# Padded row pitch for the X, Y and hidden operand buffers, with the SBUF map moved to make room

A Trainium2 kernel in raw Bass, reviewed for correctness before it was run.

## The reference

~~~python
import jax
import jax.numpy as jnp
from jax import lax
import numpy as np
D_MODEL = 2048
BATCH = 1
SEQ = 256
DEPTH = 1
CHUNK = 64
MEM_LEN = 256
FOX_HEADS = 8
FOX_HEAD_DIM = 128
FOX_WIDTH = FOX_HEADS * FOX_HEAD_DIM
LRU_WIDTH = 1024
LRU_BLOCKS = 8
LRU_BLOCK_DIM = LRU_WIDTH // LRU_BLOCKS
LRU_CONV = 4
LRU_C = 8.0
MEM_HEADS = 4
MEM_HEAD_DIM = 256
MEM_WIDTH = MEM_HEADS * MEM_HEAD_DIM
N_BRANCH = 3
BRANCH_WIDTH = 1024
FFN_HIDDEN = 5632
FFN_CONV = 3
Q_BLOCK = 128
EPS = 1e-6
IN_COLS = 3 * FOX_WIDTH + FOX_HEADS + 2 * LRU_WIDTH + MEM_WIDTH + N_BRANCH * D_MODEL
kernel_name = 'fox_rglru_mem_gated_hybrid'
def rmsnorm(x, g):
    xf = x.astype(jnp.float32)
    y = xf * lax.rsqrt(jnp.mean(xf * xf, axis=-1, keepdims=True) + EPS)
    return (y * g.astype(jnp.float32)).astype(x.dtype)
def causal_depthwise_conv(x, w, b):
    k_width = w.shape[0]
    y = lax.conv_general_dilated(
        x, w[:, None, :].astype(x.dtype), window_strides=(1,),
        padding=[(k_width - 1, 0)], dimension_numbers=('NWC', 'WIO', 'NWC'),
        feature_group_count=x.shape[-1])
    return y + b.astype(x.dtype)
def forgetting_attention(q, k, v, log_f):
    b, h, s, d = q.shape
    n_blocks = s // Q_BLOCK
    c = jnp.cumsum(log_f, axis=-1)
    scale = d ** -0.5
    q_blocks = q.reshape(b, h, n_blocks, Q_BLOCK, d).transpose(2, 0, 1, 3, 4)
    c_blocks = c.reshape(b, h, n_blocks, Q_BLOCK).transpose(2, 0, 1, 3)
    key_pos = jnp.arange(s)
    def block(args):
        q_i, c_i, i = args
        logits = jnp.einsum('bhqd,bhkd->bhqk', q_i, k, preferred_element_type=jnp.float32) * scale
        logits = logits + c_i[..., None] - c[:, :, None, :]
        query_pos = i * Q_BLOCK + jnp.arange(Q_BLOCK)
        mask = key_pos[None, :] <= query_pos[:, None]
        p = jax.nn.softmax(jnp.where(mask, logits, -jnp.inf), axis=-1)
        return jnp.einsum('bhqk,bhkd->bhqd', p.astype(v.dtype), v)
    out = lax.map(block, (q_blocks, c_blocks, jnp.arange(n_blocks)))
    return out.transpose(1, 0, 3, 2, 4).reshape(b, s, h * d)
def rg_lru(x, w_a, b_a, w_x, b_x, lam):
    b, s, w = x.shape
    xb = x.reshape(b, s, LRU_BLOCKS, LRU_BLOCK_DIM)
    r = jax.nn.sigmoid(jnp.einsum('bsni,nij->bsnj', xb, w_a) + b_a).reshape(b, s, w)
    i_gate = jax.nn.sigmoid(jnp.einsum('bsni,nij->bsnj', xb, w_x) + b_x).reshape(b, s, w)
    log_a = LRU_C * r.astype(jnp.float32) * jax.nn.log_sigmoid(lam.astype(jnp.float32))
    a = jnp.exp(log_a)
    u = jnp.sqrt(-jnp.expm1(2.0 * log_a)) * (i_gate * x).astype(jnp.float32)
    def combine(left, right):
        a_l, h_l = left
        a_r, h_r = right
        return a_l * a_r, a_r * h_l + h_r
    _, hs = lax.associative_scan(combine, (a, u), axis=1)
    return hs.astype(x.dtype)
def memory_attention(q, k, v):
    b, s, h, d = q.shape
    logits = jnp.einsum('bshd,bmhd->bhsm', q, k, preferred_element_type=jnp.float32) * (d ** -0.5)
    p = jax.nn.softmax(logits, axis=-1)
    out = jnp.einsum('bhsm,bmhd->bshd', p.astype(v.dtype), v)
    return out.reshape(b, s, h * d)
def hybrid_layer(x, mem, g_mix, w_in, b_f, g_q_fox, g_k_fox, w_lru_conv, b_lru_conv,
                 w_rg_a, b_rg_a, w_rg_x, b_rg_x, lru_lambda, g_mem, w_mem_kv, g_q_mem,
                 g_k_mem, b_gate, w_branch, w_out, g_ffn, w_ffn_up, w_ffn_conv,
                 b_ffn_conv, w_ffn_down):
    b, s, _ = x.shape
    h = rmsnorm(x, g_mix)
    proj = h @ w_in
    cuts = np.cumsum([FOX_WIDTH, FOX_WIDTH, FOX_WIDTH, FOX_HEADS,
                      LRU_WIDTH, LRU_WIDTH, MEM_WIDTH]).tolist()
    fq, fk, fv, ff, lx, lg, mq, gate_logits = jnp.split(proj, cuts, axis=-1)
    q = rmsnorm(fq.reshape(b, s, FOX_HEADS, FOX_HEAD_DIM), g_q_fox).transpose(0, 2, 1, 3)
    k = rmsnorm(fk.reshape(b, s, FOX_HEADS, FOX_HEAD_DIM), g_k_fox).transpose(0, 2, 1, 3)
    v = fv.reshape(b, s, FOX_HEADS, FOX_HEAD_DIM).transpose(0, 2, 1, 3)
    log_f = jax.nn.log_sigmoid(ff.astype(jnp.float32) + b_f.astype(jnp.float32)).transpose(0, 2, 1)
    y_fox = forgetting_attention(q, k, v, log_f)
    xr = causal_depthwise_conv(lx, w_lru_conv, b_lru_conv)
    y_lru = rg_lru(xr, w_rg_a, b_rg_a, w_rg_x, b_rg_x, lru_lambda) * jax.nn.gelu(lg)
    m = mem.shape[1]
    mk, mv = jnp.split(rmsnorm(mem, g_mem) @ w_mem_kv, 2, axis=-1)
    qm = rmsnorm(mq.reshape(b, s, MEM_HEADS, MEM_HEAD_DIM), g_q_mem)
    km = rmsnorm(mk.reshape(b, m, MEM_HEADS, MEM_HEAD_DIM), g_k_mem)
    vm = mv.reshape(b, m, MEM_HEADS, MEM_HEAD_DIM)
    y_mem = memory_attention(qm, km, vm)
    branches = jnp.stack([y_fox, y_lru, y_mem], axis=2)
    y_d = jnp.einsum('bsnc,ncd->bsnd', branches, w_branch)
    gates = jax.nn.sigmoid(gate_logits.reshape(b, s, N_BRANCH, D_MODEL) + b_gate)
    merged = jnp.sum(gates * y_d, axis=2)
    x = x + merged @ w_out
    up = causal_depthwise_conv(rmsnorm(x, g_ffn) @ w_ffn_up, w_ffn_conv, b_ffn_conv)
    u_act, u_val = jnp.split(up, 2, axis=-1)
    return x + (jax.nn.gelu(u_act) * u_val) @ w_ffn_down
def setup_inputs(seed: int = 0) -> dict:
    key = jax.random.key(seed)
    ks = jax.random.split(key, 26)
    L = DEPTH
    f32 = jnp.float32
    def nrm(k, shape, fan_in):
        return jax.random.normal(k, shape, f32) * (fan_in ** -0.5)
    def gain(k, shape):
        return 1.0 + 0.02 * jax.random.normal(k, shape, f32)
    def bias(k, shape):
        return 0.01 * jax.random.normal(k, shape, f32)
    a_c = jax.random.uniform(ks[13], (L, LRU_WIDTH), f32, minval=0.9, maxval=0.999)
    sig = a_c ** (1.0 / LRU_C)
    lru_lambda = jnp.log(sig) - jnp.log1p(-sig)
    return {
        'x': jax.random.normal(ks[0], (BATCH, SEQ, D_MODEL), f32),
        'mem': jax.random.normal(ks[1], (BATCH, MEM_LEN, D_MODEL), f32),
        'g_mix': gain(ks[2], (L, D_MODEL)),
        'w_in': nrm(ks[3], (L, D_MODEL, IN_COLS), D_MODEL),
        'b_f': jax.random.uniform(ks[4], (L, FOX_HEADS), f32, minval=1.0, maxval=6.0),
        'g_q_fox': gain(ks[5], (L, FOX_HEAD_DIM)),
        'g_k_fox': gain(ks[6], (L, FOX_HEAD_DIM)),
        'w_lru_conv': nrm(ks[7], (L, LRU_CONV, LRU_WIDTH), LRU_CONV),
        'b_lru_conv': bias(ks[8], (L, LRU_WIDTH)),
        'w_rg_a': nrm(ks[9], (L, LRU_BLOCKS, LRU_BLOCK_DIM, LRU_BLOCK_DIM), LRU_BLOCK_DIM),
        'b_rg_a': bias(ks[10], (L, LRU_BLOCKS, LRU_BLOCK_DIM)),
        'w_rg_x': nrm(ks[11], (L, LRU_BLOCKS, LRU_BLOCK_DIM, LRU_BLOCK_DIM), LRU_BLOCK_DIM),
        'b_rg_x': bias(ks[12], (L, LRU_BLOCKS, LRU_BLOCK_DIM)),
        'lru_lambda': lru_lambda,
        'g_mem': gain(ks[14], (L, D_MODEL)),
        'w_mem_kv': nrm(ks[15], (L, D_MODEL, 2 * MEM_WIDTH), D_MODEL),
        'g_q_mem': gain(ks[16], (L, MEM_HEAD_DIM)),
        'g_k_mem': gain(ks[17], (L, MEM_HEAD_DIM)),
        'b_gate': bias(ks[18], (L, N_BRANCH, D_MODEL)),
        'w_branch': nrm(ks[19], (L, N_BRANCH, BRANCH_WIDTH, D_MODEL), BRANCH_WIDTH),
        'w_out': nrm(ks[20], (L, D_MODEL, D_MODEL), D_MODEL),
        'g_ffn': gain(ks[21], (L, D_MODEL)),
        'w_ffn_up': nrm(ks[22], (L, D_MODEL, 2 * FFN_HIDDEN), D_MODEL),
        'w_ffn_conv': nrm(ks[23], (L, FFN_CONV, 2 * FFN_HIDDEN), FFN_CONV),
        'b_ffn_conv': bias(ks[24], (L, 2 * FFN_HIDDEN)),
        'w_ffn_down': nrm(ks[25], (L, FFN_HIDDEN, D_MODEL), FFN_HIDDEN),
    }
def reference(x, mem, g_mix, w_in, b_f, g_q_fox, g_k_fox, w_lru_conv, b_lru_conv,
              w_rg_a, b_rg_a, w_rg_x, b_rg_x, lru_lambda, g_mem, w_mem_kv, g_q_mem,
              g_k_mem, b_gate, w_branch, w_out, g_ffn, w_ffn_up, w_ffn_conv,
              b_ffn_conv, w_ffn_down):
    for l in range(DEPTH):
        x = hybrid_layer(
            x, mem, g_mix[l], w_in[l], b_f[l], g_q_fox[l], g_k_fox[l], w_lru_conv[l],
            b_lru_conv[l], w_rg_a[l], b_rg_a[l], w_rg_x[l], b_rg_x[l], lru_lambda[l],
            g_mem[l], w_mem_kv[l], g_q_mem[l], g_k_mem[l], b_gate[l], w_branch[l],
            w_out[l], g_ffn[l], w_ffn_up[l], w_ffn_conv[l], b_ffn_conv[l], w_ffn_down[l])
    return x
_drawn_inputs = setup_inputs
def setup_inputs(seed=0):
    import zlib
    import numpy as np
    out = dict(_drawn_inputs(seed))
    spreads = {}
    factors = {'g_mix': 6.025,
     'g_q_fox': 8.0,
     'g_k_fox': 8.0,
     'b_lru_conv': 4.009,
     'b_rg_a': 50.786,
     'b_rg_x': 40.59,
     'g_mem': 8.0,
     'g_q_mem': 8.0,
     'g_k_mem': 8.0,
     'b_gate': 31.368,
     'g_ffn': 12.454,
     'b_ffn_conv': 25.305}
    for name, (base, spread) in spreads.items():
        noise = np.random.default_rng([zlib.crc32(name.encode()), seed]).standard_normal(out[name].shape)
        drawn = base * np.exp(spread * noise) if base else spread * noise
        out[name] = jnp.asarray(drawn.astype(out[name].dtype))
    for name, factor in factors.items():
        out[name] = (out[name] * factor).astype(out[name].dtype)
    return out
~~~

## The kernel before

This version passed the check below.

Parts that the change does not touch are left out, as marked.

~~~python
from contextlib import ExitStack
import numpy as np
import concourse.bass as bass
from concourse import mybir
ALU = mybir.AluOpType
ACT = mybir.ActivationFunctionType
F32 = mybir.dt.float32
F32R = mybir.dt.float32r
AX_X = mybir.AxisListType.X
P = 128
T = 256
D = 2048
KT = D // P
BW = 1024
BT = BW // P
FFN = 5632
FT = FFN // P
EPS = 1e-6
UK, UC = 4, 256
SLOTS = 4
GELU_C, GELU_S = 0.044715, float(np.sqrt(2.0 / np.pi))
MASKED = -1e30
HR = 40
CW = P + T
COL_Q, COL_K, COL_V, COL_FF = 0, BW, 2 * BW, 3 * BW
COL_LX = 3 * BW + 8
COL_LG, COL_MQ, COL_GATE = COL_LX + BW, COL_LX + 2 * BW, COL_LX + 3 * BW
PHASES = [("mv", 1, 2, 8, 512), ("mk", 1, 2, 8, 512), ("mq", 1, 2, 8, 512), ("lru", 4, 2, 4, 256), ("v", 1, 2, 8, 512),
          ("kq", 1, 4, 8, 512)]
for _q in range(4):
    PHASES += [(f"gate{_q}", 3, 2, 4, 256), (f"branch{_q}", 3, 2, 2, 256)]
PHASES += [("out", 1, 4, KT // 2, 512), ("up", FT // 2, 2, 4, 256), ("down", 1, 4, FT // 2, 512)]
NG = {_name: _ng for _name, _, _ng, _, _ in PHASES}
WIDE = {_name for _name, _, _, _, _cols in PHASES if _cols == 512}
U0, G0 = {}, {}
GROUPS = []
_u = 0
for _name, _n, _ng, _per, _ in PHASES:
    U0[_name], G0[_name] = _u, len(GROUPS)
    for _i in range(_n):
        for _w in range(_ng):
            GROUPS.append((_name, _i, _w, (_ng * (_per - 1) + _w) if _name == "mv" else _u + _per - 1))
            _u += _per
U_ALL = _u
PAR = {}
_c = 0
for _name, _n in [("g_mem", KT), ("g_mix", KT), ("g_ffn", KT), ("b_gate", 3 * KT), ("w_fconv", 3 * 2 * FT),
                  ("b_fconv", 2 * FT), ("w_lconv", 4 * BT), ("b_lconv", BT), ("b_a", BT), ("b_x", BT),
                  ("lam", BT), ("g_q", 1), ("g_k", 1), ("g_qm", 2), ("g_km", 2), ("b_f", 1)]:
    PAR[_name] = _c
    _c += _n
N_PAR = _c
def _attention(masked):
    by_head = lambda *steps: [f"{step}{h}" for h in range(2) for step in steps]
    return {
        "pe": ["scores", "transposes", "values"],
        "act": by_head("exp") + ["weights_copied", "y_hi"],
        "dve": by_head(*(["masked"] if masked else []), "row_max") + by_head("row_inv", "weights") + ["y_lo"],
        "pool": [],
    }
NORMED = [("mk", 0), ("mk", 1), ("mq", 0), ("mq", 1), ("kq", 0), ("kq", 1), ("kq", 2), ("kq", 3)]
NORM_GROUP = [G0[_name] + _w for _name, _w in NORMED]
KINDS = [
    ("mem", 2, _attention(False)),
    ("lru", 4, {
        "pe": ["gates"],
        "act": ["gelu_square", "gate_tanh", "exps", "gelu_tanh", "root", "y_hi"],
        "dve": ["log_a", "ix", "decay_sq", "u", "scan", "gelu", "y", "y_lo"],
        "pool": ["gelu_poly", "gelu_cube", "a_sq"],
    }),
    ("decay", 1, {
        "pe": ["logits"],
        "act": ["exp", "ln"],
        "dve": ["x_low", "w_low", "z_high", "z", "abs", "one_plus", "is_one", "minus_one", "inverse", "ratio", "ratio1",
                "log1p", "log_f", "c", "bias0", "bias1"],
        "pool": [],
    }),
    ("fox", 4, _attention(True)),
]
LEN = {k: {e: len(s) for e, s in steps.items()} for k, _, steps in KINDS}
STEP = {k: {e: {n: j + 1 for j, n in enumerate(s)} for e, s in steps.items()} for k, _, steps in KINDS}
BASE, _sum = {}, {"pe": 0, "act": 0, "dve": 1, "pool": 0}
for _k, _n, _ in KINDS:
    BASE[_k] = dict(_sum)
    for _e in _sum:
        _sum[_e] += _n * LEN[_k][_e]
SIDE_ALL = dict(_sum)
def side_count(kind, m, engine, step):
    return m * LEN[kind][engine] + (BASE[kind][engine] + (STEP[kind][engine][step] if step else 0))
def at(const, i, coef):
    return const if i is None else i * coef + const
def hybrid_layer_kernel(nc, xT, x_rows, memT, first_data, par, shapes_const, w_units, w_ff, w_rg, out):
    with ExitStack() as ctx:
        KB = 1024
        SB0 = 16512
        TOP = 212856
        def sb(name, shape, offset, dt=F32):
            return nc.alloc_sbuf_tensor_at(name, shape, dt, offset=SB0 + int(offset))
        def sem(name):
            return ctx.enter_context(nc.semaphore(name))
        W = sb("W", [P, SLOTS, UK, 2, UC], 0, F32R)
        raw = sb("raw", [P, SLOTS, UK, UC], 32 * KB)
        def wide_before(g):
            return sum(name in WIDE for name, _, _, _ in GROUPS[:g])
        X = sb("X", [P, KT, 2, T], 48 * KB, F32R)
        xs = sb("xs", [P, KT, T], 80 * KB)
        x_tok = sb("x_tok", [P, 2, D], 80 * KB)
        Y = sb("Y", [P, 3, BT, 2, T], 96 * KB, F32R)
        M0, G_0, T0 = 144 * KB, 176 * KB, 192 * KB
        XM = sb("XM", [P, KT, 2, T], M0, F32R)
        merged = sb("merged", [P, KT, 2, T], M0, F32R)
        first_area = sb("mem_raw", [P, 24 * T], 94 * KB)
        mem_raw = first_area[:, 2 * T:18 * T].rearrange("p (k t) -> p k t", t=T)
        first_raw = [first_area[:, 16 * T:20 * T], first_area[:, 20 * T:24 * T], first_area[:, 0:4 * T]]
        unit_halves = [[first_area[:, o * T:(o + 2) * T].rearrange("p (k c) -> p k c", k=2) for o in offsets]
                       for offsets in ((18, 20), (22, 0))]
        def mem_slot(kt):
            return (kt + 14) % KT
        x_n = sb("x_n", [P, KT, T], 128 * KB)
        sq0 = {"mem": sb("sq_mem", [P, 4, UK, T], 64 * KB), "x": sb("sq_x", [P, 4, UK, T], 112 * KB)}
        sum1 = sb("sum1", [P, 2, T], G_0 + 12 * KB)
        rstd_x = sb("rstd_x", [P, 1, T], G_0 + 8 * KB)
        ff_raw = sb("ff_raw", [P, KT, 8], G_0 + 10 * KB)
        ff_w = sb("ff_w", [P, KT, HR], T0, F32R)
        mem_v = sb("mem_v", [P, 2, BW], G_0)
        def attention_buffers(tag, bases):
            return {n: sb(f"{tag}_{n}", shape, base) for (n, shape), base in zip(
                [("kT", [P, BT, T]), ("qT", [P, BT, T]), ("S", [P, 2, 2, T]), ("PT", [P, 2, 2, T])], bases)}
        att = {"mem": attention_buffers("mem", [(96 + o) * KB for o in (0, 8, 16, 20)]),
               "fox": attention_buffers("fox", [M0 + o * KB for o in (0, 8, 16, 20)])}
        causal = lambda t: t.rearrange("p h a t -> p h (a t)")[:, :, 0:CW]
        v_all = sb("v_all", [P, 2, BW], M0 + 24 * KB)
        normed = sb("normed", [P, 2, 2 * UC], G_0 + 12 * KB)
        square = {"mem": sb("mem_square", [P, 2, 2 * UC], 120 * KB), "fox": sb("fox_square", [P, 2, 2 * UC], 108 * KB)}
        lx_pad = sb("lx_pad", [P, 2, 3 + T], M0)
        _o = M0 + 2080
        lru = {}
        for n in ["lg", "rg", "xr", "ra", "a", "aa", "tn", "ix", "hs", "gg"]:
            shape = [P, 2, 2, P] if n == "rg" else [P, 2, T]
            lru[n] = sb(f"lru_{n}", shape, _o)
            _o += 2 * KB
        dec = {n: sb(f"dec_{n}", [8, T], G_0 + (12 + j) * KB) for j, n in enumerate(["z", "e", "u", "r"])}
        dec_l = sb("dec_l", [8, T], T0 + 2 * KB + 512)
        c_rows = nc.dram_tensor("c_rows", (8, T), F32, kind="Internal").ap()
        c_all = sb("c_all", [P, 8, T], 96 * KB)
        key_bias = sb("key_bias", [P, 8, CW], G_0)
        gates = sb("gates", [P, 3, 2, 2, T], G_0)
        acc = sb("acc", [P, 2, 2, T], G_0 + 12 * KB)
        yd = sb("yd", [P, 2, T], T0 + 64)
        sq2 = sb("sq2", [P, 2, 512], G_0)
        diag2 = sb("diag2", [P, 2, P], G_0 + 4 * KB)
        rstd2 = sb("rstd2", [P, T], T0 + 5 * KB)
        hidden = sb("hidden", [P, FT, 2, T], 96 * KB, F32R)
        up_pad = {w: sb(f"up_pad{w}", [P, 2, 2 + T], 184 * KB + w * 2080) for w in range(2)}
        up_c = {w: sb(f"up_c{w}", [P, 2, T], 184 * KB + 4160 + w * 2048) for w in range(2)}
        low = sb("low", [P, 2, 2, T], T0 + 6 * KB)
        next_free = [202 * KB]
        def const_sb(name, shape):
            t = sb(name, shape, next_free[0])
            next_free[0] += -(-4 * int(np.prod(shape[1:])) // 32) * 32
            return t
        par_sb = const_sb("par_sb", [P, N_PAR])
        ident = const_sb("ident", [P, P])
        rows_sel = const_sb("rows_sel", [P, 10])
        mask = const_sb("mask", [P, CW])
        ones = const_sb("ones", [P, P])
        half_bg = const_sb("half_bg", [P, 3 * KT])
        half_ba = const_sb("half_ba", [P, BT])
        half_bx = const_sb("half_bx", [P, BT])
        ls4 = const_sb("ls4", [P, BT])
        rstd_tok = const_sb("rstd_tok", [P, 2])
        head_ss = const_sb("head_ss", [P, 2, 4])
        head_rms = const_sb("head_rms", [P, 2, 4])
        mem_eps = const_sb("mem_eps", [P, 2])
        gk_s = const_sb("gk_s", [P, 1])
        gkm_s = const_sb("gkm_s", [P, 2])
        stat = const_sb("stat", [P, 3, 4])
        eps = const_sb("eps", [P, 4])
        ss2 = const_sb("ss2", [P, 2, 4])
        ss2_all = const_sb("ss2_all", [P, 2])
        lam_t = {n: sb(f"lam_{n}", [P, BT], G_0 + 11 * KB + 32 * j) for j, n in enumerate(["t", "e", "u", "m", "d", "l"])}
        assert next_free[0] <= TOP, next_free[0]
        psG = ctx.enter_context(nc.psum_tensor("psG", [P, 4, 512], F32))
        psM = ctx.enter_context(nc.psum_tensor("psM", [P, 4, 512], F32))
        raw_full = [sem(f"raw_full{s}") for s in range(SLOTS)]
        first_copied, first_hi, first_lo = sem("first_copied"), sem("first_hi"), sem("first_lo")
        first_in = [sem(f"first_in{c}") for c in range(3)]
        hi_done, lo_done = sem("hi_done"), sem("lo_done")
        pe_units = sem("pe_units")
        low_copied, evac_done = sem("low_copied"), sem("evac_done")
        side = {e: sem(f"side_{e}") for e in ("pe", "act", "dve", "pool")}
        mem_in = [sem(f"mem_in{c}") for c in range(4)]
        x_in = [sem(f"x_in{c}") for c in range(4)]
        gain_in, par_in, const_in, ff_in, rg_in = sem("gain_in"), sem("par_in"), sem("const_in"), sem("ff_in"), sem("rg_in")
        setup, ones_set, sum_step = sem("setup"), sem("ones_set"), {n: sem(f"sum_step_{n}") for n in ("mem", "x")}
        act_warm = sem("act_warm")
        sq_done = {n: sem(f"sq_done_{n}") for n in ("mem", "x")}
        summed = {n: sem(f"summed_{n}") for n in ("mem", "x")}
        mem_ss, mem_eps_set, mem_root, mem_rstd = sem("mem_ss"), sem("mem_eps_set"), sem("mem_root"), sem("mem_rstd")
        head_squares, head_root, head_inverse, turned, turned_out = \
            sem("head_squares"), sem("head_root"), sem("head_inverse"), sem("turned"), sem("turned_out")
        ss_done, rstd_done = sem("ss_done"), sem("rstd_done")
        x_scaled = sem("x_scaled")
        memX_hi, memX_lo, xX_hi, xX_lo = sem("memX_hi"), sem("memX_lo"), sem("xX_hi"), sem("xX_lo")
        ff_hi, ff_lo = sem("ff_hi"), sem("ff_lo")
        lam_act, lam_dve = sem("lam_act"), sem("lam_dve")
        c_out, c_in = sem("c_out"), sem("c_in")
        lru_conv0, lru_taps = sem("lru_conv0"), sem("lru_taps")
        gate_ready = sem("gate_ready")
        gated, acc_added, merged_hi, merged_lo = sem("gated"), sem("acc_added"), sem("merged_hi"), sem("merged_lo")
        x_tok_in = sem("x_tok_in")
        x2_turned, x2_sq, x2_sum, x2_diag, x2_ss, root_done = \
            sem("x2_turned"), sem("x2_sq"), sem("x2_sum"), sem("x2_diag"), sem("x2_ss"), sem("root_done")
        h2_hi, h2_lo, up_scaled = sem("h2_hi"), sem("h2_lo"), sem("up_scaled")
        conv0, tap1, tap0, gelu_done = sem("conv0"), sem("tap1"), sem("tap0"), sem("gelu_done")
        prod_done, hidden_hi, hidden_lo = sem("prod_done"), sem("hidden_hi"), sem("hidden_lo")
        first_half, out_done = sem("first_half"), sem("out_done")
        out_stored, last_stored = sem("out_stored"), sem("last_stored")
        def p1(name, j, n=1):
            return par_sb[:, bass.ds(j + PAR[name], n)]
        out_rows = out.rearrange("(t p) d -> p t d", p=P)
        def columns(w):
            return slice(w * 512, (w + 1) * 512)
        def turned_x2(k):
            return psM[:, 2 * (k // 4 % 2) + k % 4 // 2, k % 2 * T:(k % 2 + 1) * T]
        def is_zero(m):
            return isinstance(m, int) and m == 0
        def f32(ap):
            return ap.bitcast(F32)
        QUARTER0, QUARTER_UNITS = U0["gate0"], U0["gate1"] - U0["gate0"]
        QUARTER_GROUPS = G0["gate1"] - G0["gate0"]
        quarter_groups = {last + 4 - QUARTER0: (ph[:-1], i, w, g - G0["gate0"])
                          for g, (ph, i, w, last) in enumerate(GROUPS) if ph in ("gate0", "branch0")}
        block = ctx.enter_context(nc.Block())
        @block.sync
        def _(sp):
            def load(u):
                if u >= 2 + SLOTS:
                    sp.wait_ge(lo_done, u - 3)
                sp.dma_start(raw[:, u % SLOTS], w_units[u].rearrange("p (k c) -> p k c", k=UK)).then_inc(raw_full[u % SLOTS], 16)
            for c in range(3):
                sp.dma_start(first_raw[c], first_data[:, c]).then_inc(first_in[c], 16)
            def mem_tiles(c):
                sp.dma_start(mem_raw[:, 4 * c - 2:4 * c + 2], memT[:, 4 * c:4 * c + 4]).then_inc(mem_in[c], 16)
            load(2)
            mem_tiles(1)
            load(3)
            load(4)
            mem_tiles(2)
            load(5)
            load(6)
            mem_tiles(3)
            load(7)
            sp.dma_start(par_sb[:, KT:], par[:, KT:]).then_inc(par_in, 16)
            for c in range(4):
                load(8 + c)
                if c == 3:
                    sp.wait_ge(lo_done, 2)
                sp.dma_start(xs[:, 4 * c:4 * c + 4], xT[:, 4 * c:4 * c + 4]).then_inc(x_in[c], 16)
            sp.dma_start(rows_sel[:], shapes_const[:, P + CW:]).then_inc(const_in, 16)
            sp.dma_start(ident[:], shapes_const[:, 0:P]).then_inc(const_in, 16)
            sp.dma_start(mask[:], shapes_const[:, P:P + CW]).then_inc(const_in, 16)
            sp.dma_start(ff_raw[:], w_ff).then_inc(ff_in, 16)
            with sp.Fori(3, U_ALL // SLOTS) as i:
                for s in range(SLOTS):
                    sp.wait_ge(lo_done, i * SLOTS + (s - 3))
                    src = w_units[bass.ds(i * SLOTS + s, 1)].rearrange("a p (k c) -> p (a k) c", k=UK)
                    sp.dma_start(raw[:, s], src).then_inc(raw_full[s], 16)
            for t in range(2):
                sp.wait_ge(out_done, t + 1)
                sp.dma_start(out_rows[:, t, columns(3)], x_tok[:, t, columns(3)]).then_inc(last_stored, 16)
            sp.wait_ge(last_stored, 32)
        @block.tensor
        def _(pe):
            def mm(*a, **kw):
                return nc.tensor.matmul(*a, skip_group_check=True, **kw)
            def group(phase, i, w, operand, hooks, per=4, coef=8, ready=None,
                      before=(0, 0)):
                b = 2 * (w % 2)
                g = G0[phase] + w
                if i is not None or g >= 2:
                    pe.wait_ge(evac_done, at(g - 1, i, NG[phase]) + before[1])
                last = per * UK - 1
                for n in range(per):
                    u = U0[phase] + per * w + n
                    s = u % SLOTS
                    pe.wait_ge(lo_done, at(u + 1, i, coef) + before[0])
                    if ready is not None:
                        ready(n)
                    for k in range(UK):
                        kt = n * UK + k
                        x_hl = operand(kt)
                        halves = [slice(t * P, t * P + P) for t in range(2)]
                        for t, ts in enumerate(halves):
                            mm(psG[:, b + t, :], W[:, s, k, 0, ts], x_hl, start=kt == 0, stop=False)
                        for t, ts in enumerate(halves):
                            ins = mm(psG[:, b + t, T:], W[:, s, k, 1, ts], x_hl[:, 0], start=False, stop=kt == last)
                    ins.then_inc(pe_units, 1)
                    if per * w + n in hooks:
                        hooks[per * w + n]()
            def wide_unit(u, n, per, b, operand):
                s = u % SLOTS
                for k in range(2):
                    kt = 2 * n + k
                    x_hl = operand(kt)
                    for x_part, w_part in ((0, 0), (0, 1), (1, 0)):
                        if u < 2 and x_part == 0:
                            if w_part == 0:
                                pe.wait_ge(memX_hi, k + 1)
                                pe.wait_ge(hi_done, u + 1) if k else pe.wait_ge(first_hi if u else first_copied, 1)
                            else:
                                pe.wait_ge(first_lo if k == 0 else lo_done, u + 1)
                        if x_part == 1 and operand is m_op and u < 16:
                            pe.wait_ge(memX_lo, kt + 1)
                        for t in range(2):
                            ins = mm(psG[:, b + t, :], x_hl[:, x_part, t * P:t * P + P], W[:, s, 2 * k:2 * k + 2, w_part],
                                     start=kt == 0 and x_part + w_part == 0, stop=kt == 2 * per - 1 and x_part == 1)
                ins.then_inc(pe_units, 1)
            def wide_group(phase, w, operand, hooks, ready=None, per=8, units=None):
                g = G0[phase] + w
                pe.wait_ge(evac_done, g - 1)
                for n in range(units or per):
                    u = U0[phase] + per * w + n
                    pe.wait_ge(lo_done, u + 1)
                    if ready is not None:
                        ready(n)
                    wide_unit(u, n, per, 2 * (w % 2), operand)
                    if n in hooks:
                        hooks[n]()
            def side_waits(**need):
                for e, v in need.items():
                    if not is_zero(v):
                        pe.wait_ge(side[e], v)
            def done(ins):
                ins.then_inc(side["pe"], 1)
            def turn(j, **banks_free):
# ... lines 337 to 350 left out
            def attention_hooks(kind, m):
                A = att[kind]
# ... lines 353 to 409 left out
            def decay_hooks():
                def logits():
                    side_waits(dve=side_count("decay", 0, "dve", None), act=side_count("decay", 0, "act", None))
                    pe.wait_ge(ff_lo, 1)
                    for kt in range(KT):
                        ins = mm(psM[0:HR, 0, :], ff_w[:, kt], X[:, kt], start=kt == 0, stop=kt == KT - 1)
                    done(ins)
                return {1: logits}
# ... lines 418 to 470 left out
            def turn_x2(w):
                def hook():
# ... lines 473 to 475 left out
                    for d in range(4):
                        for t in range(2):
                            k = 4 * w + d
                            ins = nc.tensor.transpose(turned_x2(k)[:, t * P:(t + 1) * P], x_tok[:, t, k * P:(k + 1) * P], ident[:])
                    ins.then_inc(x2_turned, 1)
                return hook
# ... lines 482 to 491 left out
            plain("up", None, {0: turn_x2(3), 3: x2_sums}, ready=lambda n: pe.wait_ge(h2_lo, n + 1))
            with pe.Fori(1, FT // 2) as i:
                plain("up", i, {})
            hidden_op = lambda kt: hidden[:, kt]
            per = FT // 2
            wide_group("down", 0, hidden_op, {}, ready=lambda n: pe.wait_ge(hidden_lo, n + 1), per=per)
            for w in range(1, 4):
# ... lines 499 to 501 left out
            for t in range(2):
                for k in range(2):
                    x_hl = hidden_op(FT - 2 + k)
                    for x_part, w_part in ((0, 0), (0, 1), (1, 0)):
                        ins = mm(psG[:, 2 + t, :], x_hl[:, x_part, t * P:t * P + P], W[:, s, 2 * k:2 * k + 2, w_part],
# ... lines 507 to 523 left out
        def _(act):
# ... lines 525 to 530 left out
            def copy_low(g, last, i=None, coef=8, groups=2):
# ... lines 532 to 534 left out
                b = 2 * (g % 2)
                nc.scalar.activation(low[:, g % 2], psG[:, b:b + 2, T:], ACT.Copy).then_inc(low_copied, 1)
            def wait(**need):
                for e, v in need.items():
# ... lines 539 to 578 left out
            def exp(kind, m):
                A = att[kind]
# ... lines 581 to 591 left out
            def weights_copied(kind, m):
                A = att[kind]
# ... lines 594 to 610 left out
            L = lru
            def conv0_(kind, m):
# ... lines 613 to 615 left out
                for b in range(2):
                    ins = nc.scalar.activation(L["xr"][:, b], lx_pad[:, b, 3:], ACT.Identity,
                                               bias=p1("b_lconv", m * 2 + b), scale=p1("w_lconv", m * 2 + (3 * BT + b)))
                ins.then_inc(lru_conv0, 1)
            def gelu_square(kind, m):
# ... lines 621 to 656 left out
            def gained_hi(dst, src, gain, tiles):
                for k in tiles:
                    ins = nc.scalar.activation(dst[:, k, 0, :], src[:, k], ACT.Copy, scale=p1(gain, k))
                return ins
            act.dma_start(par_sb[:, 0:KT], par[:, 0:KT]).then_inc(gain_in, 16)
            act.wait_ge(ones_set, 1)
            nc.scalar.activation(stat[:, 0, 0:1], ones[:, 0:1], ACT.Copy).then_inc(act_warm, 1)
# ... lines 664 to 680 left out
            def start_steps(u):
# ... lines 682 to 694 left out
                if 13 <= u < 17:
                    c = u - 13
                    act.wait_ge(x_in[c], 16)
                    nc.scalar.activation(sq0["x"][:, c], xs[:, 4 * c:4 * c + 4], ACT.Square).then_inc(sq_done["x"], 1)
                if u == 33:
                    act.wait_ge(ff_in, 16)
# ... lines 701 to 740 left out
            def quarter(q, first=False):
                for k in range(4, QUARTER_UNITS + 4):
# ... lines 743 to 750 left out
                    if group and kind == "gate":
                        act.wait_ge(evac_done, at(G0["gate0"] + n + 1, q, QUARTER_GROUPS))
                        for t in range(2):
                            ins = nc.scalar.activation(gates[:, i, w, t], gates[:, i, w, t], ACT.Tanh, scale=0.5,
                                                       bias=half_bg[:, bass.ds(q * 4 + (i * KT + 2 * w + t), 1)])
                        ins.then_inc(gate_ready, 1)
                    if group and kind == "branch" and i == 2:
# ... lines 758 to 763 left out
            def x2_squares(w):
# ... lines 765 to 767 left out
                for t in range(2):
                    ins = nc.scalar.activation(sq2[:, t], x_tok[:, t, columns(w)], ACT.Square, accum_out=ss2[:, t, w:w + 1])
                ins.then_inc(x2_sq, 1)
            def x2_hi(w):
# ... lines 772 to 782 left out
            def up_conv0(i, w):
                act.wait_ge(up_scaled, i * 2 + (w + 1))
                for t in range(2):
                    ins = nc.scalar.activation(up_c[w][:, t], up_pad[w][:, t, 2:], ACT.Identity,
                                               bias=p1("b_fconv", i * 2 + (w * FT + t)),
                                               scale=p1("w_fconv", i * 2 + (2 * 2 * FT + w * FT + t)))
                ins.then_inc(conv0, 1)
            def up_iteration(i, split_next, first=False):
                U = U0["up"]
# ... lines 792 to 797 left out
                if first:
                    act.wait_ge(x2_ss, 1)
                    root_mean_square(rstd2[:], psM[:, 0, 0:T]).then_inc(root_done, 1)
                up_conv0(i, 0)
                split_next(0)
                act.wait_ge(tap0, i * 2 + 1)
                nc.scalar.activation(up_c[0][:], up_c[0][:], ACT.Gelu_apprx_tanh).then_inc(gelu_done, 1)
                split_next(1)
                split_next(2)
# ... lines 807 to 809 left out
                act.wait_ge(prod_done, i + 1)
                nc.scalar.activation(hidden[:, bass.ds(i * 2, 2), 0, :], up_c[1][:], ACT.Copy).then_inc(hidden_hi, 1)
            up_iteration(0, lambda k: split(U0["up"] + 8 + k), first=True)
            with act.Fori(1, FT // 2 - 1) as i:
                up_iteration(i, lambda k: split(U0["up"] + 8 + k, i))
            with act.Fori(FT // 2 - 1, FT // 2) as i:
                up_iteration(i, lambda k: split(U0["down"] + k))
            for u in range(U0["down"] + 4, U_ALL):
                split(u)
        @block.vector
        def _(dve):
            V = nc.vector
# ... lines 822 to 828 left out
            def add_low(g, dst, i=None, groups=2):
                dve.wait_ge(low_copied, at(g + 1 - wide_before(g), i, groups))
                b = 2 * (g % 2)
                V.tensor_tensor(dst, psG[:, b:b + 2, 0:T], low[:, g % 2], ALU.add).then_inc(evac_done, 1)
            def wait(**need):
                for e, v in need.items():
# ... lines 835 to 854 left out
            def row_max(kind, m):
                A = att[kind]
# ... lines 857 to 862 left out
                for h in range(2):
                    S = causal(A["S"])[:, h]
# ... lines 865 to 869 left out
            def weights(kind, m):
                A = att[kind]
                for h in range(2):
# ... lines 873 to 875 left out
                    for qt in range(2):
                        n = 2 * h + qt
                        S = A["S"][:, h, qt] if kind == "mem" else causal(A["S"])[:, h, slice(0, P) if qt == 0 else slice(P, CW)]
# ... lines 879 to 887 left out
            L = lru
            def taps(kind, m):
                for n in (2, 1, 0):
# ... lines 891 to 894 left out
                    for b in range(2):
                        ins = V.scalar_tensor_tensor(L["xr"][:, b], lx_pad[:, b, n:n + T], p1("w_lconv", m * 2 + (n * BT + b)),
                                                     L["xr"][:, b], ALU.mult, ALU.add)
                    ins.then_inc(lru_taps, 1)
# ... lines 899 to 1000 left out
            def start_steps(u):
# ... lines 1002 to 1020 left out
                if u == 8:
                    dve.wait_ge(par_in, 16)
                    V.tensor_scalar(gk_s[:], p1("g_k", 0), float(np.sqrt(128)), None, ALU.mult)
                    V.tensor_scalar(gkm_s[:], p1("g_km", 0, 2), 16.0, None, ALU.mult)
                    V.tensor_scalar(half_bg[:], p1("b_gate", 0, 3 * KT), 0.5, None, ALU.mult)
                    V.tensor_scalar(half_ba[:], p1("b_a", 0, BT), 0.5, None, ALU.mult)
                    V.tensor_scalar(half_bx[:], p1("b_x", 0, BT), 0.5, None, ALU.mult).then_inc(setup, 1)
                    V.scalar_tensor_tensor(lt["t"][:], p1("lam", 0, BT), -1.0, p1("lam", 0, BT), ALU.mult, ALU.max).then_inc(lam_dve, 1)
                if u == 9:
                    dve.wait_ge(setup, 1)
# ... lines 1031 to 1042 left out
                if u == 36:
# ... lines 1044 to 1050 left out
                    dve.wait_ge(lam_dve, 8)
                    V.scalar_tensor_tensor(lt["d"][:], p1("lam", 0, BT), 0.0, lt["e"][:], ALU.min, ALU.subtract).then_inc(lam_dve, 1)
                    dve.wait_ge(lam_dve, 9)
                    V.tensor_scalar(ls4[:], lt["d"][:], 4.0, None, ALU.mult).then_inc(side["dve"], 1)
# ... lines 1055 to 1061 left out
                if 25 <= u < 29:
                    c = u - 25
                    dve.wait_ge(rstd_done, 1)
                    V.tensor_tensor(x_n[:, 4 * c:4 * c + 4], xs[:, 4 * c:4 * c + 4],
                                    rstd_x[:].to_broadcast([P, 4, T]), ALU.mult).then_inc(x_scaled, 1)
                if 26 <= u < 30:
# ... lines 1068 to 1138 left out
            def x2_add(w):
# ... lines 1140 to 1142 left out
                b = 2 * (w % 2)
                tiles = x_tok[:, :, columns(w)]
                V.tensor_tensor(tiles, psG[:, b:b + 2, :], tiles, ALU.add).then_inc(evac_done, 1)
            def x2_lo(w):
# ... lines 1147 to 1165 left out
            for w in range(2):
                ins = V.memset(up_pad[w][:, :, 0:2], 0.0)
            ins.then_inc(setup, 1)
            dve.wait_ge(setup, 3)
            def up_scale(i, w):
                dve.wait_ge(evac_done, at(G0["up"] + w + 1, i, 2))
                V.tensor_tensor(up_pad[w][:, :, 2:], up_pad[w][:, :, 2:], rstd2.rearrange("p (a t) -> p a t", a=1).to_broadcast([P, 2, T]),
                                ALU.mult).then_inc(up_scaled, 1)
            def up_taps(i, w):
                for n, s_from, s_to in ((1, conv0, tap1), (0, tap1, tap0)):
                    dve.wait_ge(s_from, i * 2 + (w + 1))
                    for t in range(2):
                        ins = V.scalar_tensor_tensor(up_c[w][:, t], up_pad[w][:, t, n:n + T],
                                                     p1("w_fconv", i * 2 + (n * 2 * FT + w * FT + t)),
                                                     up_c[w][:, t], ALU.mult, ALU.add)
                    ins.then_inc(s_to, 1)
            def up_iteration(i, split_next, first=False):
                U = U0["up"]
                for k in range(4, 7):
# ... lines 1185 to 1187 left out
                    if first and k == 5:
                        x2_diagonal()
                add_low(G0["up"], up_pad[0][:, :, 2:], i)
                split(U + 7, i)
                if first:
                    dve.wait_ge(root_done, 2)
                    V.reciprocal(rstd2[:], rstd2[:]).then_inc(rstd_done, 1)
                    dve.wait_ge(rstd_done, 2)
                up_scale(i, 0)
                up_taps(i, 0)
                for k in range(3):
                    split_next(k)
                add_low(G0["up"] + 1, up_pad[1][:, :, 2:], i)
                up_scale(i, 1)
                split_next(3)
                up_taps(i, 1)
                dve.wait_ge(tap0, i * 2 + 2)
                dve.wait_ge(gelu_done, i + 1)
                V.tensor_tensor(up_c[1][:], up_c[0][:], up_c[1][:], ALU.mult).then_inc(prod_done, 1)
                dve.wait_ge(hidden_hi, i + 1)
                hs = hidden[:, bass.ds(i * 2, 2)]
                V.tensor_tensor(hs[:, :, 1, :], up_c[1][:], f32(hs[:, :, 0, :]), ALU.subtract).then_inc(hidden_lo, 1)
            up_iteration(0, lambda k: split(U0["up"] + 8 + k), first=True)
            with dve.Fori(1, FT // 2 - 1) as i:
                up_iteration(i, lambda k: split(U0["up"] + 8 + k, i))
            with dve.Fori(FT // 2 - 1, FT // 2) as i:
                up_iteration(i, lambda k: split(U0["down"] + k))
            for w in range(4):
                per = FT // 2
                for u in range(U0["down"] + per * w + 4, U0["down"] + per * (w + 1) + 4):
                    if u == U0["down"] + per * (w + 1) + 3 and w < 3:
                        dve.wait_ge(pe_units, u - 3)
                        b = 2 * (w % 2)
                        tiles = x_tok[:, :, columns(w)]
                        V.tensor_tensor(tiles, psG[:, b:b + 2, :], tiles, ALU.add).then_inc(evac_done, 1)
                    if u < U_ALL:
                        split(u)
            for t in range(2):
                dve.wait_ge(first_half, 1) if t == 0 else dve.wait_ge(pe_units, U_ALL)
                tiles = x_tok[:, t, columns(3)]
                V.tensor_tensor(tiles, psG[:, 2 + t, :], tiles, ALU.add).then_inc(out_done, 1)
        @block.gpsimd
        def _(pool):
            G = nc.gpsimd
# ... lines 1232 to 1243 left out
            L = lru
# ... lines 1245 to 1258 left out
            pool.wait_ge(x_scaled, 4)
            G.dma_start(x_tok[:], x_rows).then_inc(x_tok_in, 16)
            for w in range(3):
                pool.wait_ge(evac_done, G0["down"] + w + 1)
                G.dma_start(out_rows[:, :, columns(w)], x_tok[:, :, columns(w)]).then_inc(out_stored, 16)
            pool.wait_ge(out_stored, 48)
def _unit(w, source):
# ... lines 1266 to 1301 left out
def _tokens_last(x):
    return np.ascontiguousarray(x.T.reshape(KT, P, T).transpose(1, 0, 2))
def _columns(v):
    return np.reshape(v, (-1, P)).T
def kernel(x, mem, g_mix, w_in, b_f, g_q_fox, g_k_fox, w_lru_conv, b_lru_conv, w_rg_a, b_rg_a, w_rg_x, b_rg_x,
# ... lines 1307 to 1310 left out
    A = np.asarray
# ... lines 1312 to 1323 left out
    weights = {"w_in": A(w_in)[0], "w_mem_kv": A(w_mem_kv)[0], "w_branch": A(w_branch)[0].reshape(3 * BW, D),
               "w_out": A(w_out)[0], "w_up": A(w_ffn_up)[0], "w_down": A(w_ffn_down)[0]}
    ff = weights["w_in"][:, COL_FF:COL_FF + 8].reshape(KT, P, 8).transpose(1, 0, 2)
    memT = _tokens_last(A(mem)[0])
    units = np.stack([_unit(weights, source) for source in _unit_sources()])
# ... lines 1329 to 1339 left out
    args = [nc.dram_tensor(n, a.shape, mybir.dt.from_np(a.dtype), kind="ExternalInput").ap() for n, a in arrays.items()]
    args.append(nc.dram_tensor("out", (T, D), F32, kind="ExternalOutput").ap())
# ... lines 1342 to 1345 left out
~~~

## The change

The split high/low operand buffers `X`, `Y` and `hidden` get four spare floats after each 2*T row, so consecutive k tiles sit 2064 bytes apart instead of exactly 2 KiB. A slice and `rearrange` keep the old four- or five-dimensional view, so no consumer changes its indexing. The regions behind the grown buffers move up by 256 bytes or 1 KiB, and `rstd2` and `low` move down within their area so that everything still ends at the constants at 202 KB.

~~~diff
--- before.py
+++ after.py
@@ -101,13 +101,13 @@
         W = sb("W", [P, SLOTS, UK, 2, UC], 0, F32R)
         raw = sb("raw", [P, SLOTS, UK, UC], 32 * KB)
         def wide_before(g):
             return sum(name in WIDE for name, _, _, _ in GROUPS[:g])
-        X = sb("X", [P, KT, 2, T], 48 * KB, F32R)
-        xs = sb("xs", [P, KT, T], 80 * KB)
-        x_tok = sb("x_tok", [P, 2, D], 80 * KB)
-        Y = sb("Y", [P, 3, BT, 2, T], 96 * KB, F32R)
-        M0, G_0, T0 = 144 * KB, 176 * KB, 192 * KB
+        X = sb("X", [P, KT, 2 * T + 4], 48 * KB, F32R)[:, :, 0:2 * T].rearrange("p k (a t) -> p k a t", a=2)
+        xs = sb("xs", [P, KT, T], 80 * KB + 256)
+        x_tok = sb("x_tok", [P, 2, D], 80 * KB + 256)
+        Y = sb("Y", [P, 3, BT, 2 * T + 4], 96 * KB + 256, F32R)[:, :, :, 0:2 * T].rearrange("p n k (a t) -> p n k a t", a=2)
+        M0, G_0, T0 = 144 * KB + 1024, 176 * KB + 1024, 192 * KB + 1024
         XM = sb("XM", [P, KT, 2, T], M0, F32R)
         merged = sb("merged", [P, KT, 2, T], M0, F32R)
         first_area = sb("mem_raw", [P, 24 * T], 94 * KB)
         mem_raw = first_area[:, 2 * T:18 * T].rearrange("p (k t) -> p k t", t=T)
@@ -148,13 +148,13 @@
         acc = sb("acc", [P, 2, 2, T], G_0 + 12 * KB)
         yd = sb("yd", [P, 2, T], T0 + 64)
         sq2 = sb("sq2", [P, 2, 512], G_0)
         diag2 = sb("diag2", [P, 2, P], G_0 + 4 * KB)
-        rstd2 = sb("rstd2", [P, T], T0 + 5 * KB)
-        hidden = sb("hidden", [P, FT, 2, T], 96 * KB, F32R)
-        up_pad = {w: sb(f"up_pad{w}", [P, 2, 2 + T], 184 * KB + w * 2080) for w in range(2)}
-        up_c = {w: sb(f"up_c{w}", [P, 2, T], 184 * KB + 4160 + w * 2048) for w in range(2)}
-        low = sb("low", [P, 2, 2, T], T0 + 6 * KB)
+        rstd2 = sb("rstd2", [P, T], T0 + 4 * KB)
+        hidden = sb("hidden", [P, FT, 2 * T + 4], 96 * KB + 256, F32R)[:, :, 0:2 * T].rearrange("p k (a t) -> p k a t", a=2)
+        up_pad = {w: sb(f"up_pad{w}", [P, 2, 2 + T], 185 * KB + w * 2080) for w in range(2)}
+        up_c = {w: sb(f"up_c{w}", [P, 2, T], 185 * KB + 4160 + w * 2048) for w in range(2)}
+        low = sb("low", [P, 2, 2, T], T0 + 5 * KB)
         next_free = [202 * KB]
         def const_sb(name, shape):
             t = sb(name, shape, next_free[0])
             next_free[0] += -(-4 * int(np.prod(shape[1:])) // 32) * 32
~~~

## The check

The check is the build for the chip, then a run in the instruction-level simulator with its race detector on. The run must end, and the outputs must be finite and agree with the reference within bounds. The ways it can end:

A. it passes
B. a data race: two accesses to the same memory (SBUF, PSUM or DRAM) that nothing orders, a PSUM bank conflict among them
C. a semaphore race: a wait that different increments can meet, or an increment or clear that is not ordered with a wait and can change what the wait sees
D. deadlock or hang: instructions wait on each other for ever, whether the build finds the cycle, the simulator stops, or the run times out
E. NaN or inf turns up in an output or on the way
F. wrong values: finite, but they differ from the reference by more than the check allows
G. a read of memory that was never written or still holds another tile's data, or an access out of bounds
H. the build refuses the kernel: no space, an operand or instruction that the hardware rules do not allow, or a check of the builder such as low-precision accumulation
I. the chip stops the program with an error

## The review, before the run

The arithmetic does not change, so the risk lies in the SBUF map. Offsets below are relative to `SB0`.

**Grown buffers, checked**
- `X`: 16 × 516 × 4 = 33024 bytes, 48 KB to 80 KB+256. `xs` and `x_tok` start exactly there. Safe.
- `Y`: 24 × 2064 = 49536 bytes, 96 KB+256 to 144 KB+640. `M0` is 145 KB. Safe.
- `hidden`: 44 × 2064 = 90816 bytes, ending at 184 KB+960, below `up_pad` at 185 KB. Safe.
- `up_c[1]` ends at 185 KB+4160+4096 = 193 KB+64, which is `T0`+64. Safe.
- `ff_w` and `dec_l` end at `T0`+3.5 KB. `rstd2` takes `T0`+4..5 KB and `low` takes +5..9 KB, which ends at 202 KB. Safe.
- Everything based on `M0` or `G_0` moves by the same 1 KiB and keeps its relative aliasing. Safe.
- Views: each k row still holds 2*T contiguous floats, so `x_hl` is still one run of 512. `bass.ds` on an AP is already used on `w_units`. Safe.

**What did not move**
`xs` and `x_tok` are each 16 KB and now span 80 KB+256 to **96 KB+256**. Three neighbours keep their old bases:
- `first_area` at 94 KB, whose `mem_raw` slot 0 (memory tile 2) starts at 96 KB.
- `att["mem"]["kT"]`, at `(96 + o) * KB` with o = 0.
- `c_all = sb("c_all", [P, 8, T], 96 * KB)`.

Each of these now shares bytes 96 KB to 96 KB+256 with `xs`/`x_tok`. In `x_tok` those bytes are token tile 1, columns 1984 to 2047. In `xs` they are tile 15, tokens 192 to 255. In `c_all` and `kT` they are tile 0, columns 0 to 63. Before the change `xs` and `x_tok` stopped at 96 KB, so none of these three buffers touched them there.

**x_tok against c_all (least trust)**
Pool loads the rows with `G.dma_start(x_tok[:], x_rows).then_inc(x_tok_in, 16)`, guarded by `pool.wait_ge(x_scaled, 4)`. That guard says `x_n` has consumed `xs`; it says nothing about `c_all`. The rows must survive until `x2_add`, `V.tensor_tensor(tiles, psG[...], tiles, ALU.add)`, in the out phase.

The decay step fills `c_all` by DMA and its values feed the key bias. The old map needed no edge between `x_tok_in` and `c_all`, and the diff adds none. If the `x_tok` load comes first, the `c_all` write is not ordered after it. If `c_all` comes first, the `x_tok` write is not ordered after the readers of `c_all`. Sharing a queue would not help: the Trainium skill's "DMA: Bandwidth & Descriptors" page says that two DMAs on one queue are ordered only by waiting on the completion semaphore.

**x_tok and xs against mem kT**
`mk` occupies units 16 to 31, and its normed transposes fill `kT` soon after each group. DVE reads `xs` tiles 12 to 15 at step 28 for `x_n`, and the `x_tok` load may start after that. No visible wait was written to separate these from writes to `kT`.

**xs against mem_raw**
The chunk 3 load of `xs` follows `load(11)`, hence `lo_done` ≥ 8, plus a wait for `lo_done` ≥ 2. The split of memory tile 2 is probably ordered through PE unit 3. The reads that compute the memory squares are in lines not shown, and this wait may not cover them.

**If the detector saw none of this**
Columns 1984 to 2047 of 128 tokens would carry cumulative decay values, or head 0's decay row would carry x. Either is finite and far from the reference. A clean pass would need those bytes to be dead, and they are not.

**Semaphores and PSUM**
No count, wait or bank changes, so deadlock, semaphore races and bank conflicts keep their former status. Deliberate overlays already exist at fixed offsets, so the builder is unlikely to refuse another.

Chances: A 4%, B 77%, C 1%, D 1%, E 1%, F 12%, G 2%, H 2%, I 0%.

Forecast: B.

## The result

The version failed with a data race.

~~~text
RaceCondition: Single-core race (core 0)
READ(mem_raw_57) without proper synchronization with prior op WRITE(xs_52) that updates x_in3 to 16, but this READ only waited on x_in3 >= 0. The prior op is SDMA packets on HWDGE queue of SP (qSPDynamicHW) engines 0,1,2,3,4,5,6,7,8,9,10,11,12,13,14,15 (#20 on engine 0).
Prior Instruction I-163 :  SP DMACopy wait:S[lo_done]>=2 out=[dt.float32@xs_52_set+3072:[[4096, 128], [1, 1024]]] in=[dt.float32@xT_set+3072:[[4096, 128], [1, 1024]]] queue=qSPDynamicHW mode=Copy oob_is_err=True cce_op=AluOpType.bypass single_packet=False ant_dge_precooked=True  update:S[x_in3]+=16
Current Instruction I-5053 : ACT Activation wait:S[first_in2]>=16 out=[dt.float32@sq_mem_59_set:[[4096, 128], [1, 1024]]] in=[dt.float32@mem_raw_57_set+512:[[6144, 128], [1, 1024]], 0, 1, 0] func=ActivationFunctionType.Square  update:S[sq_done_mem]++1
~~~

## The repair

A later version passed the same check. Against the failing version:

~~~diff
--- before.py
+++ after.py
@@ -103,27 +103,27 @@
         def wide_before(g):
             return sum(name in WIDE for name, _, _, _ in GROUPS[:g])
         X = sb("X", [P, KT, 2 * T + 4], 48 * KB, F32R)[:, :, 0:2 * T].rearrange("p k (a t) -> p k a t", a=2)
         xs = sb("xs", [P, KT, T], 80 * KB + 256)
         x_tok = sb("x_tok", [P, 2, D], 80 * KB + 256)
         Y = sb("Y", [P, 3, BT, 2 * T + 4], 96 * KB + 256, F32R)[:, :, :, 0:2 * T].rearrange("p n k (a t) -> p n k a t", a=2)
         M0, G_0, T0 = 144 * KB + 1024, 176 * KB + 1024, 192 * KB + 1024
         XM = sb("XM", [P, KT, 2, T], M0, F32R)
         merged = sb("merged", [P, KT, 2, T], M0, F32R)
-        first_area = sb("mem_raw", [P, 24 * T], 94 * KB)
+        first_area = sb("mem_raw", [P, 24 * T], 94 * KB + 256)
         mem_raw = first_area[:, 2 * T:18 * T].rearrange("p (k t) -> p k t", t=T)
         first_raw = [first_area[:, 16 * T:20 * T], first_area[:, 20 * T:24 * T], first_area[:, 0:4 * T]]
         unit_halves = [[first_area[:, o * T:(o + 2) * T].rearrange("p (k c) -> p k c", k=2) for o in offsets]
                        for offsets in ((18, 20), (22, 0))]
         def mem_slot(kt):
             return (kt + 14) % KT
         x_n = sb("x_n", [P, KT, T], 128 * KB)
-        sq0 = {"mem": sb("sq_mem", [P, 4, UK, T], 64 * KB), "x": sb("sq_x", [P, 4, UK, T], 112 * KB)}
+        sq0 = {"mem": sb("sq_mem", [P, 4, UK, T], 64 * KB), "x": sb("sq_x", [P, 4, UK, T], 112 * KB + 256)}
         sum1 = sb("sum1", [P, 2, T], G_0 + 12 * KB)
         rstd_x = sb("rstd_x", [P, 1, T], G_0 + 8 * KB)
         ff_raw = sb("ff_raw", [P, KT, 8], G_0 + 10 * KB)
         ff_w = sb("ff_w", [P, KT, HR], T0, F32R)
         mem_v = sb("mem_v", [P, 2, BW], G_0)
         def attention_buffers(tag, bases):
             return {n: sb(f"{tag}_{n}", shape, base) for (n, shape), base in zip(
                 [("kT", [P, BT, T]), ("qT", [P, BT, T]), ("S", [P, 2, 2, T]), ("PT", [P, 2, 2, T])], bases)}
         att = {"mem": attention_buffers("mem", [(96 + o) * KB for o in (0, 8, 16, 20)]),
@@ -136,19 +136,19 @@
         _o = M0 + 2080
         lru = {}
         for n in ["lg", "rg", "xr", "ra", "a", "aa", "tn", "ix", "hs", "gg"]:
             shape = [P, 2, 2, P] if n == "rg" else [P, 2, T]
             lru[n] = sb(f"lru_{n}", shape, _o)
             _o += 2 * KB
         dec = {n: sb(f"dec_{n}", [8, T], G_0 + (12 + j) * KB) for j, n in enumerate(["z", "e", "u", "r"])}
         dec_l = sb("dec_l", [8, T], T0 + 2 * KB + 512)
         c_rows = nc.dram_tensor("c_rows", (8, T), F32, kind="Internal").ap()
-        c_all = sb("c_all", [P, 8, T], 96 * KB)
+        c_all = sb("c_all", [P, 8, T], 96 * KB + 256)
         key_bias = sb("key_bias", [P, 8, CW], G_0)
         gates = sb("gates", [P, 3, 2, 2, T], G_0)
         acc = sb("acc", [P, 2, 2, T], G_0 + 12 * KB)
         yd = sb("yd", [P, 2, T], T0 + 64)
         sq2 = sb("sq2", [P, 2, 512], G_0)
         diag2 = sb("diag2", [P, 2, P], G_0 + 4 * KB)
         rstd2 = sb("rstd2", [P, T], T0 + 4 * KB)
         hidden = sb("hidden", [P, FT, 2 * T + 4], 96 * KB + 256, F32R)[:, :, 0:2 * T].rearrange("p k (a t) -> p k a t", a=2)
         up_pad = {w: sb(f"up_pad{w}", [P, 2, 2 + T], 185 * KB + w * 2080) for w in range(2)}
~~~

## Which parts matter

Each of these was run through the same check:

- only the part of the repair at lines 112 to 112 (from `first_area = sb("mem_raw", [P, 24 * T], 94 * KB)`) of the failing version: failed with a data race ("RaceCondition: Single-core race (core 0) / WRITE(sq_x_60) without proper synchronization with prior op READ(mem_raw_57) which is Activation instruction #34, but this WRITE is only synchronized with Activation instructions through #23. / Prior Instruction I-5068 : ACT Activation out=[dt.float32@sq_mem_59_set+3072:[[4096, 128], [1, 1024]]] in=[dt.float32@mem_raw_57_set+3584:[[6144, 128], [1, 1024]], 0, 1, 0] func=ActivationFunctionType.Square  update:S[sq_done_mem]++1")
- only the part of the repair at lines 120 to 120 (from `sq0 = {"mem": sb("sq_mem", [P, 4, UK, T], 64 * KB), "x": sb("sq_x", [P`) of the failing version: failed with a data race, as before
- only the part of the repair at lines 145 to 145 (from `c_all = sb("c_all", [P, 8, T], 96 * KB)`) of the failing version: failed with a data race, as before
- the repair without its part at lines 112 to 112 (from `first_area = sb("mem_raw", [P, 24 * T], 94 * KB)`) of the failing version: failed with a data race, as before
- the repair without its part at lines 120 to 120 (from `sq0 = {"mem": sb("sq_mem", [P, 4, UK, T], 64 * KB), "x": sb("sq_x", [P`) of the failing version: failed with a data race ("RaceCondition: Single-core race (core 0) / WRITE(sq_x_60) without proper synchronization with prior op READ(mem_raw_57) which is Activation instruction #34, but this WRITE is only synchronized with Activation instructions through #23. / Prior Instruction I-5068 : ACT Activation out=[dt.float32@sq_mem_59_set+3072:[[4096, 128], [1, 1024]]] in=[dt.float32@mem_raw_57_set+3584:[[6144, 128], [1, 1024]], 0, 1, 0] func=ActivationFunctionType.Square  update:S[sq_done_mem]++1")
- the repair without its part at lines 145 to 145 (from `c_all = sb("c_all", [P, 8, T], 96 * KB)`) of the failing version: failed with a data race ("RaceCondition: Single-core race (core 0) / WRITE(x_tok_53) without proper synchronization with prior op WRITE(c_all_94) that updates c_in to 16, but this WRITE only waited on c_in >= 0. Both are SDMA packets (numbered per (queue, engine) ring, over the whole run, in the order their producers registered them): prior is packets on SWDGE queue 0 (qPoolDynamic) engines 0,1,2,3,4,5,6,7,8,9,10,11,12,13,14,15 (#9 on engine 0); current is packets on SWDGE queue 0 (qPoolDynamic) engines 0,1,2,3,4,5,6,7,8,9,10,11,12,13,14,15 (#10 on engine 0): same ring (engine 0)")

## Why

**The arithmetic.** All offsets are from `SB0`. The change moves `xs` to `80 * KB + 256`, so its 16 KB end at 96 KB+256. `first_area` stays at 94 KB, and `mem_raw` starts 2T floats (2 KB) into it, at 96 KB exactly. The two now share 256 bytes per partition.

The tool's two instructions meet there:
- The write `xs_52_set+3072` with count 1024 covers 92 KB+256 to 96 KB+256. It is the c = 3 chunk of `xs`.
- The read `mem_raw_57_set+512` with count 1024 covers 96 KB to 100 KB, that is, slots 0 to 3 of `mem_raw`.
- The common part is 64 floats: tile 15, tokens 192 to 255 of `xs`, and the first 64 tokens of slot 0. By `mem_slot`, slot 0 is memory tile 2.

**Why nothing orders them.** `xs` and `first_area` already overlapped before the change, from 94 to 96 KB. Those bytes are `first_area[:, 0:2T]`, the offset-0 entry in the second list of `unit_halves`. The line `sp.wait_ge(lo_done, 2)` fits that overlap: two splits finished means the raw weight half is dead.

The memory square is a different reader, on ACT. The printed instruction waits on `first_in2` and increments `sq_done_mem`, and SP's block never waits on that. `load(11)` already made SP wait for `lo_done` ≥ 8, and by the tool's finding even that did not cover the square. The tool took the DMA write as the earlier access, and the square had waited for `x_in3` ≥ 0, meaning not at all. The step at which ACT issues the squares is in lines left out.

**The repair, by its runs.**
- `first_area` to `94 * KB + 256` cures the reported race. `mem_raw` again starts where `xs` ends, and the guarded 2 KB overlap returns to its old shape. The repair without this line fails as before.
- `sq0["x"]` to `112 * KB + 256` is needed because of that move. In the failing version `mem_raw` ended at 112 KB, where `sq_x` began. After the move it ends at 112 KB+256, so the square reading `mem_raw_57_set+3584` (108 KB+256 to 112 KB+256) touches the first 256 bytes of `sq_x`. The run with only the `first_area` line reports that race. The `sq0` line is not part of the original fault, and alone it leaves the failure as it was.
- `c_all` to `96 * KB + 256` cures a second fault of the same origin. `x_tok` also ends at 96 KB+256 and lay over the start of `c_all`. Without this line the tool reports that `WRITE(x_tok_53)`, with `WRITE(c_all_94)` as the prior op, "only waited on c_in >= 0". Both are on one SWDGE ring, which does not order their writes. The first race hid this one.

All three lines are needed together. They cure the races by making the bytes disjoint; no wait was added.

**What stays open.** The repaired version leaves `att["mem"]["kT"]` at 96 KB, still under the last 256 bytes of `xs` and `x_tok`. The moved `sq_x` now reaches 256 bytes into `x_n`. Both pass the check. The `x_n` write waits on `rstd_done`, but the rest of the ordering is in lines left out. No run shows what values the failing version would have produced.

## On a chip

Yes. The Trainium skill's "Trainium Architecture — The Big Picture" says that engines synchronise only through semaphores and that unsynchronised access to one memory is a real hazard. If the `xs` data lands before the square, 64 memory tokens have their memory tile 2 values replaced by values from tile 15 of `xs` in their sum of squares, and so get a wrong norm with no error raised; whether that happens depends on timing, and no chip run is shown.

## The review in hindsight

The forecast B was right. The deciding step was to go past the buffers that moved and ask which ones had not: `xs` and `x_tok` now end at 96 KB+256, and three neighbours kept their bases. Both faults of the failing version, `xs` against `mem_raw` and `x_tok` against `c_all`, are on that list. The rule about two DMAs on one queue was also applied correctly.

The item given least trust, `x_tok` against `c_all`, was a real fault. The first report, however, came from the item listed last, left at "this wait may not cover them". The visible code allowed a firmer judgement. `unit_halves` places a weight half at `first_area[:, 0:2T]`, exactly the 94 to 96 KB that `xs` covered before, so `lo_done` ≥ 2 fits that overlap and not `mem_raw`. SP's block, shown in full, has no wait on `sq_done`. Only an indirect chain through lines left out could have ordered the square, so the proof itself was out of reach.

The `kT` suspicion did not become a fault: the repaired version keeps that overlap and passes.

## What to carry to other kernels

When a buffer in a hand-laid memory map grows or moves, list every buffer whose base did not change and recompute its overlap with the new end, down to the last bytes. An existing wait between two overlaid buffers may cover no more than the bytes and the reader it was written for; extending the overlap can bring in new readers on other engines. Moving a neighbour to fix one overlap can push its far end into the next buffer, so recheck both ends after each move. A first race report can hide a second one from the same change.
